# A change to a kernel

A Trainium2 kernel in Tile for eight cores. Each change is traced through the code before it is run; then its result is given, and at the end why.

## The inputs

From the reference program:

~~~python
D_MODEL = 1024
BATCH = 1
SEQ = 512
DEPTH = 2
DEC_BATCH = 1
DEC_SEQ = 512
PAST_LEN = 128
GRID_W = 64
HEAD_DIM = 64
EPS = 1e-6
ATTN_HEADS = 8
ATTN_KV_HEADS = 2
Q_BLOCK = 128
ROPE_THETA = 10000.0
GLA_HEADS = 4
GLA_RANK = 16
GLA_TAU = 16.0
GLA_CHUNK = 64
MLSTM_HEADS = 4
MLSTM_CHUNK = 64
ATTN_W = ATTN_HEADS * HEAD_DIM
KV_W = ATTN_KV_HEADS * HEAD_DIM
GLA_W = GLA_HEADS * HEAD_DIM
MLSTM_W = MLSTM_HEADS * HEAD_DIM
MIX_W = ATTN_W + GLA_W + MLSTM_W
D_FF = 2816
CONV_WIDTH = 3
IN_SPLITS = (ATTN_W, KV_W, KV_W,
             GLA_W, GLA_W, GLA_W, GLA_W, 2 * GLA_RANK,
             MLSTM_W, MLSTM_W, MLSTM_W, MLSTM_W, 4 * MLSTM_HEADS)
IN_DIM = sum(IN_SPLITS)
kernel_name = "hybrid_bidir_encoder_heads"
_drawn_inputs = setup_float32
def setup_float32(seed: int = 0) -> dict:
    key = jax.random.key(0)
    ks = jax.random.split(key, 20)
    f32 = jnp.float32
    nrm = lambda k, shape, scale: scale * jax.random.normal(k, shape, f32)
    gain = lambda k, shape: 1.0 + 0.02 * jax.random.normal(k, shape, f32)
    f_bias = jnp.linspace(3.0, 6.0, MLSTM_HEADS, dtype=f32)
    mlstm_gate_b = jnp.concatenate([nrm(ks[9], (DEPTH, 2, MLSTM_HEADS), 0.1),
                                    f_bias + nrm(ks[10], (DEPTH, 2, MLSTM_HEADS), 0.1)], axis=1)
    return {
        'x_prompt': jax.random.normal(ks[0], (BATCH, SEQ, D_MODEL), f32),
        'x_sample': jax.random.normal(ks[1], (DEC_BATCH, DEC_SEQ, D_MODEL), f32),
        'norm_mix_g': gain(ks[2], (DEPTH, D_MODEL)),
        'w_in': nrm(ks[3], (DEPTH, D_MODEL, IN_DIM), D_MODEL ** -0.5),
        'attn_qn_g': gain(ks[4], (DEPTH, HEAD_DIM)),
        'attn_kn_g': gain(ks[5], (DEPTH, HEAD_DIM)),
        'gla_gate_w2': nrm(ks[6], (DEPTH, 2, GLA_RANK, GLA_W), GLA_RANK ** -0.5),
        'gla_gate_b': nrm(ks[7], (DEPTH, 2, GLA_W), 0.1),
        'gla_norm_g': gain(ks[8], (DEPTH, HEAD_DIM)),
        'mlstm_gate_b': mlstm_gate_b,
        'mlstm_norm_g': gain(ks[11], (DEPTH, HEAD_DIM)),
        'w_out': nrm(ks[12], (DEPTH, MIX_W, D_MODEL), MIX_W ** -0.5),
        'norm_ffn_g': gain(ks[13], (DEPTH, D_MODEL)),
        'w_up': nrm(ks[14], (DEPTH, D_MODEL, 2 * D_FF), D_MODEL ** -0.5),
        'conv_w': nrm(ks[15], (DEPTH, CONV_WIDTH, 2 * D_FF), CONV_WIDTH ** -0.5),
        'conv_b': nrm(ks[16], (DEPTH, 2 * D_FF), 0.02),
        'w_down': nrm(ks[17], (DEPTH, D_FF, D_MODEL), D_FF ** -0.5),
    }
def setup_float32(seed=0):
    import zlib
    import numpy as np
    out = dict(_drawn_inputs(seed))
    spreads = {}
    factors = {'attn_qn_g': 8.0,
     'attn_kn_g': 8.0,
     'gla_gate_b': 2.803,
     'gla_norm_g': 5.219,
     'mlstm_norm_g': 3.19,
     'norm_ffn_g': 2.768,
     'conv_b': 2.809}
    for name, (base, spread) in spreads.items():
        noise = np.random.default_rng([zlib.crc32(name.encode()), seed]).standard_normal(out[name].shape)
        drawn = base * np.exp(spread * noise) if base else spread * noise
        out[name] = jnp.asarray(drawn.astype(out[name].dtype))
    for name, factor in factors.items():
        out[name] = (out[name] * factor).astype(out[name].dtype)
    return out
def setup_inputs():
    return {k: jnp.asarray(v).astype(jnp.bfloat16) for k, v in setup_float32(0).items()}
~~~

## The kernel

This version passes the check below. Parts that the changes do not touch are left out, as marked.

~~~python
import math
import numpy as np
import concourse.bass as bass
from concourse import mybir
from concourse.libnrt import PhysicalAddress, get_dma_mask_from_physical, logical_to_physical_core_id
BF = mybir.dt.bfloat16
F32 = mybir.dt.float32
F16 = mybir.dt.float16
ACT = mybir.ActivationFunctionType
OP = mybir.AluOpType
AX = mybir.AxisListType
ET = mybir.EngineType
EPS = 1e-6
NARM = 512
ds = bass.ds
def input_shard_spec():
    return {}
def _tables():
    r = np.arange(512)
    row, col = (r // 64).astype(np.float32), (r % 64).astype(np.float32)
    inv = np.power(np.float32(10000.0), -np.arange(16, dtype=np.float32) / np.float32(16)).astype(np.float32)
    ang = np.stack([row[:, None] * inv, col[:, None] * inv], axis=1)
    c, s = np.cos(ang), np.sin(ang)
    cc = np.stack([c, c], axis=2).reshape(512, 64)
    ss = np.stack([-s, s], axis=2).reshape(512, 64)
    tok = lambda a: a.reshape(4, 128, 64).transpose(1, 0, 2).reshape(128, 256)
    i = np.arange(128)
    ident = np.eye(128)
    trif = (i[:, None] <= i[None, :]).astype(np.float32)
    trib = (i[:, None] >= i[None, :]).astype(np.float32)
    lo, hi = (i <= 63).astype(np.float32)[:, None], (i > 63).astype(np.float32)[:, None]
    blo, bhi = (i < 63).astype(np.float32)[:, None], (i >= 63).astype(np.float32)[:, None]
    b16 = np.concatenate([ident, trif, trib, -np.ones((128, 128)), trif - lo, trib - bhi, hi, lo, bhi, blo], axis=1).astype(np.float16)
    sel = np.zeros((128, 2), np.float32)
    sel[0, 0] = sel[32, 1] = -1.0
    b32 = np.concatenate([ident, ident[::-1], -trif, -trib, sel], axis=1).astype(np.float32)
    return b16, b32, np.concatenate([tok(cc), tok(ss)], axis=1).astype(np.float32)
def _mates(arm, dists):
    rank = arm.logical % 8
    base = arm.logical - rank
    out = []
    for d in dists:
        lg = base + (rank ^ d)
        ph = logical_to_physical_core_id(lg, arm.node_id_4, trn_type="TRN2")
        out.append((rank ^ d, PhysicalAddress.from_phys(ph), get_dma_mask_from_physical(arm.pa.phys, ph)))
    return rank, out
def _engines(mates, n):
    taken, res = 0, []
    for _, _, m in mates:
        free = [e for e in range(16) if (m & ~taken) >> e & 1][:n]
        assert len(free) == n
        mask = sum(1 << e for e in free)
        taken |= mask
        res.append(mask)
    return res
def kernel(tc, ins, outs):
    nc = tc.nc
    V, S, P, G = nc.vector, nc.scalar, nc.tensor, nc.gpsimd
    pools = [
        tc.tile_pool(name="const", bufs=1),
        tc.tile_pool(name="wts", bufs=1),
        tc.tile_pool(name="wk", bufs=1),
        tc.tile_pool(name="ps", bufs=1, space=bass.MemoryType.PSUM),
    ]
    cp, wp, wk, pp = [p.__enter__() for p in pools]
    def mm(shape=(128, 512), dt=F32):
        return pp.tile(list(shape), dt, name="mm", tag="mm", bufs=5)
    def acc(shape=(128, 512), dt=F32):
        return pp.tile(list(shape), dt, name="acc", tag="acc", bufs=3)
    def after(a, b):
        tc.add_manual_dep(a.ins, b.ins.name, mybir.DependencyInfo(mybir.DependencyClass.Sync, mybir.DependencyReason.DATA), reason="order")
    def table(name, *prev):
        i = S.preload_act_table_set(name)
        for p in prev:
            after(i, p)
        return i
    LNEXP, SILU = "natural_log_exp_and_others", "silu_and_others"
# ... lines 78 to 80 left out
    t16, t32, trope = _tables()
    c16d, c32d = nc.inline_tensor(t16, name="tab16"), nc.inline_tensor(t32, name="tab32")
    roped = nc.inline_tensor(trope, name="tabrope")
    NC16, NC32 = t16.shape[1], t32.shape[1]
    xf = wp.tile([128, 4, 1024], BF, name="xf", tag="WD")
    for arm in tc.SwitchCoreId([ET.Activation], n=128):
        src = ins["x_prompt" if arm.logical % 8 < 4 else "x_sample"][0]
        for T in range(4):
            S.dma_start(out=xf[:, T, :], in_=src[T * 128 : T * 128 + 128, :])
    c16 = cp.tile([128, NC16], F16, name="c16")
    c32 = cp.tile([128, NC32], F32, name="c32")
    grow = cp.tile([32, 128], BF, name="grow")
# ... lines 93 to 95 left out
    W = [dict(), dict()]
    q = nc.sync
    def load_in(l, gate=None):
        d = W[l]
        win = ins["w_in"][l].rearrange("(k p) c -> p k c", p=128)
        d["F"] = wp.tile([128, 8, 384], BF, name="WF", tag="WF")
        d["T"] = wp.tile([128, 8, 512], BF, name="WT", tag="WT")
        d["G"] = wp.tile([128, 8, 16], BF, name="WG", tag="WG")
        d["3"] = wp.tile([128, 8, 36], BF, name="WF3", tag="WF3")
        out = []
        out.append(q.dma_start(out=d["3"][:, :, 0:32], in_=win[:, :, 1792:1824]))
        out.append(q.dma_start(out=d["G"][:], in_=win[:, :, 2848:2864]))
        out.append(q.dma_start(out=d["T"][:, :, 0:128], in_=win[:, :, ds(jS * 128, 128)]))
        for i, e in enumerate((512 + (jS // 2) * 64, 640 + (jS // 2) * 64)):
            out.append(q.dma_start(out=d["T"][:, :, 128 + i * 64 : 192 + i * 64], in_=win[:, :, ds(e, 64)]))
        for i, o in enumerate((1280, 1536, 2592, 2336)):
            out.append(q.dma_start(out=d["T"][:, :, 256 + i * 64 : 320 + i * 64], in_=win[:, :, ds(jS * 64 + o, 64)]))
        for i, o in ((0, 1824), (1, 2080), (2, 768), (4, 1024)):
            out.append(q.dma_start(out=d["F"][:, :, i * 64 : i * 64 + 64], in_=win[:, :, ds(jS * 64 + o, 64)]))
        return out
    def fix_in(l):
        d = W[l]
        gv = d["G"][:].rearrange("p k (g h) -> p k g h", h=4)
        V.tensor_copy(d["3"][:, :, 32:36].unsqueeze(3), gv[:, :, :, ds(jV, 1)])
        G.tensor_copy(d["F"][:, :, 192:256], d["F"][:, :, 128:192])
        G.tensor_copy(d["F"][:, :, 320:384], d["F"][:, :, 256:320])
    def load_mid(l):
        d = W[l]
        d["O"] = wp.tile([128, 8, 1024], BF, name="WO", tag="WO")
        wo = ins["w_out"][l]
        return [
            q.dma_start(out=d["O"][:, 0:8:2, :], in_=wo[0:512, :].rearrange("(s p) c -> p s c", p=128)),
            q.dma_start(out=d["O"][0:64, 1:8:2, :], in_=wo[512:768, :].rearrange("(s p) c -> p s c", p=64)),
            q.dma_start(out=d["O"][64:128, 1:8:2, :], in_=wo[768:1024, :].rearrange("(s p) c -> p s c", p=64)),
        ]
    def load_up(l):
        d = W[l]
        d["U"] = wp.tile([128, 8, 1408], BF, name="WU", tag="WU", bufs=1)
        wu = ins["w_up"][l].rearrange("(k p) c -> p k c", p=128)
        return [
            q.dma_start(out=d["U"][:, :, 0:640], in_=wu[:, :, ds(jS * 704, 640)]),
            q.dma_start(out=d["U"][:, :, 640:1280], in_=wu[:, :, ds(jS * 704 + 2816, 640)]),
            q.dma_start(out=d["U"][:, :, 1280:1344], in_=wu[:, :, ds(jS * 704 + 640, 64)]),
            q.dma_start(out=d["U"][:, :, 1344:1408], in_=wu[:, :, ds(jS * 704 + 640 + 2816, 64)]),
        ]
    def load_dn(l, part):
        d = W[l]
        wd = ins["w_down"][l]
        if part == 0:
            d["D"] = wp.tile([128, 4, 6, 1024], BF, name="WD", tag="WD", bufs=1)
        out = []
        for r in (0, 1) if part == 0 else (2, 3):
            out.append(q.dma_start(out=d["D"][:, r, 0:5, :], in_=wd[r * 704 : r * 704 + 640, :].rearrange("(c p) n -> p c n", p=128)))
        if part == 1:
            out.append(q.dma_start(out=d["D"][0:64, :, 5, :], in_=wd.rearrange("(r f) n -> f r n", r=4)[640:704, :, :]))
        return out
    load_in(0)
    w2 = [cp.tile([96, 128], BF, name=f"w2{l}") for l in range(2)]
# ... lines 154 to 158 left out
    q.dma_start(out=c32[:], in_=c32d[:, :])
    rope = wk.tile([128, 512], F32, name="rope", tag="EB")
    q.dma_start(out=rope[:], in_=roped[:, :])
    gbb = cp.tile([128, 2, 4, 4], BF, name="gbb")
# ... lines 163 to 167 left out
    nrm = cp.tile([128, 4, 2, 64], BF, name="nrm")
    for i, k in enumerate(("attn_qn_g", "attn_kn_g", "gla_norm_g", "mlstm_norm_g")):
        q.dma_start(out=nrm[:, i].rearrange("p l d -> p (l d)"), in_=ins[k][:, :].rearrange("l d -> (l d)").partition_broadcast(128))
    load_mid(0)
    cpr = wk.tile([16, 704], BF, name="cpr", tag="dcl")
    q.dma_start(out=cpr[0:12, :], in_=ins["conv_w"][:, :, :].rearrange("l w (s f) -> (l w s) f", s=2)[:, ds(jS * 704, 704)])
    q.dma_start(out=cpr[12:16, :], in_=ins["conv_b"][:, :].rearrange("l (s f) -> (l s) f", s=2)[:, ds(jS * 704, 704)])
    load_up(0)
    ident, trif, trib, neg1, RF, RB = (c16[:, i * 128 : i * 128 + 128] for i in range(6))
    uF, uB = c16[:, 768:770], c16[:, 770:772]
    cosT = rope[:, 0:256].rearrange("p (t d) -> p t d", t=4)
    sinT = rope[:, 256:512].rearrange("p (t d) -> p t d", t=4)
    id32, rev32, ntf, ntb = (c32[:, i * 128 : i * 128 + 128] for i in range(4))
    sel = c32[:, 512:514]
    eps = cp.tile([128, 1], F32, name="eps")
    V.memset(eps[:], EPS)
    ln8 = cp.tile([128, 1], F32, name="ln8")
    V.memset(ln8[:], -math.log(8.0))
    one = cp.tile([128, 1], F32, name="one")
    V.memset(one[:], 1.0)
    zero = cp.tile([128, 1], F32, name="zero")
    V.memset(zero[:], 0.0)
    identb = cp.tile([128, 128], BF, name="identb")
    V.tensor_copy(identb[:], ident)
    negf = cp.tile([128, 128], F32, name="negf")
    V.memset(negf[:], -1.0)
    cap = []
    for dr, tri in enumerate((trif, trib)):
        c_ = cp.tile([128, 128], BF, name=f"cap{dr}")
# ... lines 197 to 200 left out
    gcol = cp.tile([128, 32], F32, name="gcol")
    V.tensor_copy(gcol[:], gp_[:, 0:32])
    x = wk.tile([128, 1024], F32, name="x")
    HT = wk.tile([128, 4, 8, 128], F16, name="HT")
    AR = wk.tile([128, 4, 6, 128], F16, name="AR")
    MR = AR[:, :, 0:2, :]
    NCH = ((0, 512), (512, 256), (768, 256))
    OUT = [nc.dram_tensor(f"gath{i}", [8, 128, w], BF) for i, (_, w) in enumerate(NCH)]
    MRow = wk.tile([64, 512], F32, name="MRow")
    G.memset(MRow[:], 0.0)
    MNat = wk.tile([64, 512], F32, name="MNat")
    G.memset(MNat[:], 0.0)
    acp = wk.tile([128, 2, 4, 33], F32, name="acp")
    G.memset(acp[:], 0.0)
    ba16 = wk.tile([96, 512], F16, name="ba16")
    G.memset(ba16[:], 0.0)
    G.memset(ba16[64:65, :], 1.0)
    TK = wk.tile([128, 4, 322], F16, name="TK")
    G.memset(TK[:, :, 0:1], 1.0)
    G.memset(TK[:, :, 321:322], 1.0)
    Tb = wk.tile([128, 4, 64], BF, name="Tb")
    G.memset(Tb[:], 0.0)
    NS = 21
# ... lines 224 to 228 left out
    cc = cc_cm.__enter__()
    sems = list(cc.sems)
    def exchange(src, dst, acq):
        sem = sems.pop(0)
        for arm in tc.SwitchCoreId([ET.Pool], n=NARM):
            rank, mates = _mates(arm, range(4))
            cc.remote_dma_fused(
                [
                    bass.RemoteDMATransfer(
                        dma_engine_mask=m,
                        srcs=[src(lg & 3)],
                        dsts=[bass.Dst(dst(rank & 3), rid=pa.rid, pnc=pa.pnc, write_sem=sem.sem)],
                    )
                    for (lg, pa, _), m in zip(mates, _engines(mates, 4))
                ]
            )
        cc.wait_inc(sem, 16, acquire=[acq])
    def normed(src, rstd, gi, put, eng):
        xs = wk.tile([128, 1024], F16, name="xs", tag="xs", bufs=2)
        V.tensor_scalar(xs[:, 0:512], src[:, 0:512], rstd, None, OP.mult)
        if eng == 0:
            S.activation(xs[:, 512:1024], src[:, 512:1024], ACT.Copy, scale=rstd)
        else:
            V.tensor_scalar(xs[:, 512:1024], src[:, 512:1024], rstd, None, OP.mult)
        for h in range(2):
            tp = mm((128, 1024), F16)
            for k in range(4):
                kk = h * 4 + k
                P.transpose(tp[:, k * 128 : k * 128 + 128], xs[:, kk * 128 : kk * 128 + 128], ident)
            tv = tp[:, 0:512].rearrange("p (k t) -> p k t", k=4)
            o = put(h)
            if h == 0:
                V.tensor_tensor(o, tv, gcol[:, gi * 8 : gi * 8 + 4].unsqueeze(2).to_broadcast([128, 4, 128]), OP.mult)
            else:
                for k in range(4):
                    S.activation(o[:, k, :], tv[:, k, :], ACT.Copy, scale=gcol[:, gi * 8 + 4 + k : gi * 8 + 5 + k])
    for T in range(4):
        ss = wk.tile([128, 4], F32, name="ss", bufs=4)
        junk = wk.tile([128, 1024], BF, name="junk", tag="xs", bufs=2)
# ... lines 268 to 273 left out
    def res_norm_gather(gi, yo, first=None):
        ss = wk.tile([128, 4], F32, name="ss", bufs=4)
        junk = wk.tile([128, 1024], BF, name="junk", tag="xs", bufs=2)
        for h in range(2):
            hs = slice(h * 512, h * 512 + 512)
            V.tensor_tensor(x[:, hs], x[:, hs], yo[h][:], OP.add)
            S.activation(junk[:, hs], x[:, hs], ACT.Square, accum_out=ss[:, h : h + 1])
            if h == 0:
                V.tensor_scalar(ss[:, 0:1], ss[:, 0:1], 1.0 / 1024, EPS, OP.mult, OP.add)
        S.activation(ss[:, 2:3], ss[:, 1:2], ACT.Ln, scale=1.0 / 1024, bias=ss[:, 0:1])
        S.activation(ss[:, 3:4], ss[:, 2:3], ACT.Exp, scale=-0.5)
        hT = wk.tile([128, 8, 128], F16, name="hT", tag="eg")
        def put(h):
            return hT[:, h * 4 : h * 4 + 4, :]
        normed(x[:], ss[:, 3:4], gi, put, 0)
        for h in range(2):
            exchange(lambda lg: put(h), lambda r: HT[:, r, h * 4 : h * 4 + 4, :], HT[:, :, h * 4 : h * 4 + 4, :])
    zp = mm((128, 1024), BF)
    for c in range(6):
        n = 128 if c < 5 else 64
        P.transpose(zp[0:n, 16 + c * 16 : 32 + c * 16], cpr[0:16, c * 128 : c * 128 + n], identb[0:16, 0:16])
    cpc = cp.tile([128, 5, 16], F32, name="cpc")
    V.tensor_copy(cpc[:], zp[:, 16:96].rearrange("p (c k) -> p c k", c=5))
    cpt = cp.tile([128, 8], F32, name="cpt")
    V.tensor_copy(cpt[0:64, :], zp[0:64, 96:112:2])
    V.tensor_copy(cpt[64:128, :], zp[0:64, 97:112:2])
    gbh = cp.tile([128, 2, 4], F32, name="gbh")
    V.tensor_copy(gbh[:].unsqueeze(3), gbb[:, :, :, ds(jV, 1)])
    ropeA, ropeB = [], []
    for l in range(2):
        g3 = wk.tile([128, 3, 64], F32, name=f"g3{l}", tag=("qa", "qb")[l])
        G.tensor_scalar(g3[:, 0, :], nrm[:, 0, l, :], 0.125, None, OP.mult)
        G.tensor_scalar(g3[:, 1, :], nrm[:, 0, l, :], 0.125, None, OP.mult)
        G.tensor_copy(g3[:, 2, :], nrm[:, 1, l, :])
        A = cp.tile([128, 4, 3, 64], F16, name=f"ropeA{l}")
        B = cp.tile([128, 4, 3, 64], F16, name=f"ropeB{l}")
        for h in range(3):
            G.tensor_tensor(A[:, :, h, :], cosT, g3[:, h, :].unsqueeze(1).to_broadcast([128, 4, 64]), OP.mult)
            for hf in range(2):
# ... lines 313 to 315 left out
                G.tensor_tensor(o, s_, g_.unsqueeze(1).to_broadcast([128, 4, 2, 16]), OP.mult)
        ropeA.append(A)
        ropeB.append(B)
    def rsqrt_cols(src, n, scale, dt=F32):
        t = wk.tile([128, 16], F32, name="rsq", bufs=3)
        o = wk.tile([128, 16], dt, name=f"rso{n}", bufs=2)
        S.activation(t[:, 0:n], src, ACT.Ln, scale=scale, bias=eps[:])
        S.activation(o[:, 0:n], t[:, 0:n], ACT.Exp, scale=-0.5)
        return o[:, 0:n]
    def bc(ap, n):
        return ap.unsqueeze(ap.ndim).to_broadcast([*ap.shape, n])
    r3 = lambda ap: ap.rearrange("p (r t) -> p r t", r=4)
    def proj(out, w):
        for k in range(8):
            i = P.matmul(r3(out), lhsT=w(k), rhs=HT[:, :, k, :], start=(k == 0), stop=(k == 7))
        return i
    def layer(l):
        d = W[l]
        f3 = mm()
        proj(f3[0:36, :], lambda k: d["3"][:, k, :])
        S.copy(ba16[0:36, :], f3[0:36, :])
        gt_ = mm((128, 1024), F16)
        for T in range(4):
            P.transpose(gt_[:, T * 4 : T * 4 + 4], ba16[32:36, T * 128 : T * 128 + 128], ident[32:36, 32:36])
        zps = mm()
        for T in range(4):
            P.matmul(zps[:, T * 128 : T * 128 + 128], lhsT=ba16[0:65, T * 128 : T * 128 + 128], rhs=w2[l][0:65, :], start=True, stop=True)
        gt = wk.tile([128, 4, 4], F32, name="gt")
        V.tensor_tensor(gt[:], gt_[:, 0:16].rearrange("p (t g) -> p t g", t=4), gbh[:, l, :].unsqueeze(1).to_broadcast([128, 4, 4]), OP.add)
        fp = wk.tile([128, 4, 2], F32, name="fp")
# ... lines 346 to 348 left out
        lf = wk.tile([128, 2, 4], F32, name="lf")
        V.scalar_tensor_tensor(lf[:].rearrange("p d t -> p t d"), gt[:, :, 2:4], 0.0, fp[:], OP.min, OP.subtract)
        cps = mm()
        for dr in range(2):
            o = dr * 4
            P.matmul(cps[:, o : o + 4], lhsT=(ntf, ntb)[dr], rhs=lf[:, dr, :], start=(dr == 0), stop=False)
            for T in (0, 1, 2) if dr == 0 else (1, 2, 3):
                a, b = (T + 1, 4) if dr == 0 else (0, T)
                P.matmul(cps[:, o + a : o + b], lhsT=negf[:], rhs=lf[:, dr, T : T + 1].to_broadcast([128, b - a]), start=False, stop=(dr == 1 and T == 3))
        nF = wk.tile([128, 8], F32, name="nF")
        V.tensor_tensor(acp[:, 0, :, 0], gt[:, :, 0], cps[:, 0:4], OP.add)
        V.tensor_tensor(acp[:, 1, :, 32], gt[:, :, 1], cps[:, 4:8], OP.add)
        V.tensor_copy(nF[:], cps[:, 0:8])
        arow = mm()
        for T in range(4):
            cs = slice(T * 128, T * 128 + 128)
            P.matmul(arow[0:33, cs], lhsT=acp[:, 0, T, :], rhs=id32, start=True, stop=False)
            P.matmul(arow[0:33, cs], lhsT=acp[:, 1, 3 - T, :], rhs=rev32, start=False, stop=True)
        V.tensor_tensor_scan(MRow[0:33, :], arow[0:33, :], zero[0:33, :].to_broadcast([33, 512]), 0.0, OP.max, OP.max)
        S.copy(MNat[32:33, :], MRow[32:33, ::-1])
        mrow = (MRow[0:1, :], MNat[32:33, :])
        lp = wk.tile([128, 512], F32, name="lp")
        ls = wk.tile([128, 4, 128], F16, name="ls")
# ... lines 372 to 375 left out
        QK = wk.tile([128, 4, 192], F16, name="QK")
        sq = wk.tile([128, 4, 192], F16, name="sq")
        ssq = wk.tile([128, 4, 3], F32, name="ssq")
        qa = wk.tile([128, 4, 192], F16, name="qa")
        qb = wk.tile([128, 4, 192], F16, name="qb")
        qr = wk.tile([128, 4, 256], F16, name="qr")
        A2, B2 = ropeA[l][:].rearrange("p t h d -> p t (h d)"), ropeB[l][:].rearrange("p t h d -> p t (h d)")
        h3 = lambda ap: ap.rearrange("p t (h d) -> p t h d", d=64)
        for T in range(4):
# ... lines 385 to 404 left out
        mq = wk.tile([64, 512], F16, name="mq")
        mk = wk.tile([64, 512], F16, name="mk")
# ... lines 407 to 416 left out
        dcl = wk.tile([128, 512], F32, name="dcl")
        V.tensor_scalar(dcl[:], dps[:], 640.0, -640.0, OP.min, OP.max)
        w8 = wk.tile([128, 4, 2], F32, name="w8")
        wd3 = wk.tile([128, 3], F32, name="wd3")
# ... lines 421 to 423 left out
        E1 = wk.tile([128, 512], F32, name="EA")
        E2 = wk.tile([128, 512], F32, name="EB")
        S.activation(E2[:], dcl[:], ACT.Exp, scale=-1.0 / 16)
        S.activation(E1[:], dcl[:], ACT.Exp, scale=1.0 / 16, bias=ln8[:])
        gk_ = mm()
        last_in = proj(gk_[:], lambda k: d["F"][:, k, 256:384])
        gq_ = mm()
        last_in = proj(gq_[:], lambda k: d["F"][:, k, 128:256])
        qe = wk.tile([128, 512], BF, name="qe")
        ke = wk.tile([128, 512], BF, name="ke")
        V.tensor_tensor(ke[:], gk_[:], E2[:], OP.mult)
        V.tensor_tensor(qe[:], gq_[:], E1[:], OP.mult)
        qT = wk.tile([128, 512], F16, name="qT")
        kT = wk.tile([128, 512], F16, name="kT")
        tpq = mm((128, 1024), F16)
        for T in range(4):
# ... lines 440 to 443 left out
        mx = wk.tile([128, 2, 4], F32, name="mx")
        dg = [wk.tile([128, 4, 128], BF, name=f"dg{h}", tag=f"dg{h}") for h in range(2)]
        for h in range(2):
            for T in range(4):
# ... lines 448 to 451 left out
                V.tensor_scalar(dg[h][:, T, :], identb[:], mx[:, h, T : T + 1], None, OP.mult)
        mps = mm()
        for dr in range(2):
            for T in range(4):
                P.matmul(mps[:, dr * 4 + T : dr * 4 + T + 1], lhsT=(MRow, MNat)[dr][0:33, T * 128 : T * 128 + 128], rhs=sel[0:33, dr : dr + 1], start=True, stop=True)
        emn = wk.tile([128, 2, 4], F32, name="emn")
        emf = emn[:].rearrange("p d t -> p (d t)")
        V.tensor_tensor(emf, nF[:], mps[:, 0:8], OP.add)
        S.activation(emf, emf, ACT.Exp)
        Es = []
        for dr in range(2):
            xp_ = mm()
            P.matmul(xp_[:], lhsT=negf[dr * 32 : dr * 32 + 1, :], rhs=mrow[dr], start=True, stop=True)
            xd_ = mm()
            P.matmul(xd_[:], lhsT=negf[dr * 32 : dr * 32 + 1, :], rhs=mrow[dr], start=True, stop=False)
            P.matmul(r3(xd_[:]), lhsT=identb[:], rhs=cap[dr][:].unsqueeze(1).to_broadcast([128, 4, 128]), start=False, stop=True)
            e_ = wk.tile([128, 4, 512], F16, name=f"E{dr}")
            bias = lambda s: acp[:, dr, s, dr * 32 : dr * 32 + 1]
            for s in range(4):
                lo, hi = (s * 128 + 128, 512) if dr == 0 else (0, s * 128)
                if hi > lo:
                    S.activation(e_[:, s, lo:hi], xp_[:, lo:hi], ACT.Exp, bias=bias(s))
            for s in range(4):
                cs = slice(s * 128, s * 128 + 128)
                S.activation(e_[:, s, cs], xd_[:, cs], ACT.Exp, bias=bias(s))
            Es.append(e_)
# ... lines 478 to 483 left out
        MX = wk.tile([128, 4, 256], F16, name="MX")
        for h in range(2):
            pT = []
            for s in range(4):
# ... lines 488 to 490 left out
                P.matmul(sp[:], lhsT=neg1, rhs=dg[h][:].rearrange("p t k -> p (t k)"), start=False, stop=True)
                p_ = wk.tile([128, 512], F16, name="pT", tag="pT", bufs=8)
# ... lines 493 to 498 left out
            rc = wk.tile([128, 4], F32, name="rc", bufs=2)
            V.reciprocal(rc[:], op_[:, :, 0])
            V.tensor_tensor(MX[:, :, h * 64 : h * 64 + 64], op_[:, :, 1:65], bc(rc[:], 64), OP.mult)
        def send_mixed(i):
            mt = mm((128, 1024), F16)
            MXT = wk.tile([128, 4, 128], F16, name="MXT", bufs=2)
            for T in range(4):
                P.transpose(mt[:, T * 128 : T * 128 + 128], MX[:, T, i * 128 : i * 128 + 128], ident)
            V.tensor_copy(MXT[:].rearrange("p t k -> p (t k)"), mt[:, 0:512])
            exchange(lambda lg: MXT[:, lg, :], lambda r: MR[:, r, i, :], MR[:, :, i, :])
# ... lines 509 to 511 left out
        ks = wk.tile([128, 4, 128], BF, name="ks")
# ... lines 513 to 517 left out
        for dr in range(2):
# ... lines 519 to 521 left out
            st = wk.tile([128, 2, 64], F32, name=f"st{dr}")
            V.tensor_scalar(Tb[o, n(1), :], gv[o, n(0), :], w(0), None, OP.mult)
            g1 = wk.tile([128, 3, 64], F32, name=f"gc{dr}")
# ... lines 525 to 531 left out
        for dr, tri in enumerate((trif, trib)):
# ... lines 533 to 537 left out
            a_ = wk.tile([128, 4, 128], BF, name=f"am{dr}")
# ... lines 539 to 546 left out
        eg = wk.tile([128, 4, 128], F32, name="eg", tag="eg")
        gc = wk.tile([128, 4, 128], F16, name="gc")
# ... lines 549 to 552 left out
        gg = wk.tile([128, 4, 64], F32, name="gg")
        G.tensor_tensor(gg[:], gc[:, :, 0:64], nrm[:, 2, l, :].unsqueeze(1).to_broadcast([128, 4, 64]), OP.mult)
        G.tensor_tensor(gg[:], gg[:], eg[:, :, 0:64], OP.mult)
        def headnorm(src, mul, out):
            s2 = wk.tile([128, 4, 64], F32, name="s2", bufs=2)
            s4 = wk.tile([128, 4], F32, name="s4", bufs=2)
            S.activation(s2[:], src, ACT.Square)
            V.tensor_reduce(s4[:], s2[:], AX.X, OP.add)
            r4 = rsqrt_cols(s4[:], 4, 1.0 / 64)
            V.tensor_tensor(s2[:], src, bc(r4, 64), OP.mult)
            V.tensor_tensor(out, s2[:], mul, OP.mult)
        headnorm(go[:], gg[:], MX[:, :, 128:192])
        hf = wk.tile([128, 4, 64], F32, name="hf", tag="dg0")
        hsum = wk.tile([128, 4, 64], F32, name="hsum", tag="dg1")
        for dr in range(2):
# ... lines 568 to 572 left out
            dn = wk.tile([128, 4], F32, name="dn", bufs=2)
# ... lines 574 to 591 left out
        def up(c0, pw):
            u = mm()
            i = proj(u[:], lambda k: d["U"][:, k, c0 : c0 + 128])
            y = wk.tile([128, 512], F16, name="y", tag="pT", bufs=8)
            S.activation(y[:], u[:], ACT.Identity, scale=pw(1), bias=pw(3))
            V.scalar_tensor_tensor(y[:, 1:512], u[:, 0:511], pw(0), y[:, 1:512], OP.mult, OP.add)
            V.scalar_tensor_tensor(y[:, 0:511], u[:, 1:512], pw(2), y[:, 0:511], OP.mult, OP.add)
            return y, i
        def par(c, s):
            def f(i):
                k = l * 6 + i * 2 + s if i < 3 else 12 + l * 2 + s
                return cpc[:, c, k : k + 1]
            return f
        def part(i):
            k = l * 3 + i if i < 3 else 6 + l
            return cpt[:, k : k + 1]
        marks = []
        for c in range(6):
            if c % 2 == 0:
                AT = wk.tile([128, 4, 2, 128], F16, name="AT", tag=("lp", "dcl", "EA")[c // 2])
# ... lines 612 to 617 left out
            else:
                yg, i = up(1280, part)
                yv = wk.tile([64, 512], F16, name="yvt", tag="pT", bufs=8)
# ... lines 621 to 623 left out
            sg = wk.tile([128, 512], F16, name="sg", tag="pT", bufs=8)
# ... lines 625 to 632 left out
            if c == 0:
                first = load_dn(l, 1)
                after(first[0], i)
                if l == 0:
                    load_in(1)
        if l == 0:
            table(LNEXP, silu)
        order = [(r, c) for c in range(6) for r in range(4)]
        def down(i, out, c0, w):
            r, c = order[i]
            n = 128 if c < 5 else 64
            return P.matmul(out, lhsT=AR[0:n, r, c, :], rhs=d["D"][0:n, r, c, c0 : c0 + w], start=(i == 0), stop=(i == len(order) - 1))
        if l == 0:
# ... lines 646 to 651 left out
            o_ = load_mid(1)
            after(o_[0], mark)
# ... lines 654 to 656 left out
        for ci, (c0, w) in enumerate(NCH):
# ... lines 658 to 660 left out
            xo = wk.tile([128, 512], BF, name="xo", bufs=3)
# ... lines 662 to 679 left out
    fin = []
    load_dn(0, 0)
    layer(0)
    ups = load_up(1)
    load_dn(1, 0)
    layer(1)
    with tc.If(nc.partition_id() == 0):
        for ci, (c0, w) in enumerate(NCH):
            cc.wait_inc(fin[ci], 64, acquire=[OUT[ci][:]])
            for b in range(2):
                nc.sync.dma_start(
# ... lines 691 to 696 left out
~~~

## The check

Each version is built for the chip and then run in the instruction-level simulator with its race detector on. The run must end, and the outputs must be finite and agree with the reference within bounds. A version can fail by a data race, a semaphore race, a deadlock, NaN or inf, wrong values, a read of memory that it has not written, or a refusal by the build. The simulator fills memory that was never written with NaN and refuses most reads of bytes that still belong to an earlier tile. Tile gives a tile its slot at its first write; tiles of one tag take their slots in the order in which the code first writes them, while other ready work may be reordered; a deadlock over slots is found when the kernel is built. The race detector takes semaphore waits and drains, with what follows from them, as order. Queue order serves between TensorE's matmuls and transposes, except in the row-tile case below; on another engine it does not order a compute instruction's write after an earlier compute instruction's read, whatever the distance. It also counts as data races, when nothing orders them, two engines on one PSUM bank and 32-partition quadrant, reads included; two matmuls from different row tiles of one tiling mode into one bank and quadrant; and two Pool instructions in which different Q7 cores both read or both write the same 16 partitions, the cores being counted from each operand's start partition. A wait on an engine's compute instruction covers its earlier compute instructions. Most reads of SBUF or PSUM bytes last written under another tensor's name are refused, padding included.

## Change 1, to the kernel above

~~~diff
--- before.py
+++ after.py
@@ -30,11 +30,8 @@
     trib = (i[:, None] >= i[None, :]).astype(np.float32)
     lo, hi = (i <= 63).astype(np.float32)[:, None], (i > 63).astype(np.float32)[:, None]
     blo, bhi = (i < 63).astype(np.float32)[:, None], (i >= 63).astype(np.float32)[:, None]
-    b16 = np.concatenate([ident, trif, trib, -np.ones((128, 128)), trif - lo, trib - bhi, hi, lo, bhi, blo], axis=1).astype(np.float16)
-    sel = np.zeros((128, 2), np.float32)
-    sel[0, 0] = sel[32, 1] = -1.0
-    b32 = np.concatenate([ident, ident[::-1], -trif, -trib, sel], axis=1).astype(np.float32)
-    return b16, b32, np.concatenate([tok(cc), tok(ss)], axis=1).astype(np.float32)
+    b16 = np.concatenate([ident, trif, trib, np.ones((128, 128)), trif - lo, trib - bhi, hi, lo, bhi, blo, ident[::-1]], axis=1).astype(np.float16)
+    return b16, np.concatenate([tok(cc), tok(ss)], axis=1).astype(np.float32)
 def _mates(arm, dists):
     rank = arm.logical % 8
     base = arm.logical - rank
@@ -69,6 +66,9 @@
         return pp.tile(list(shape), dt, name="acc", tag="acc", bufs=3)
     def after(a, b):
         tc.add_manual_dep(a.ins, b.ins.name, mybir.DependencyInfo(mybir.DependencyClass.Sync, mybir.DependencyReason.DATA), reason="order")
+    def gate(dmas, b):
+        for i in dmas:
+            after(i, b)
     def table(name, *prev):
         i = S.preload_act_table_set(name)
         for p in prev:
@@ -78,17 +78,16 @@
     table(LNEXP)
     jS = nc.sync.snap(nc.sync.partition_id() % 4)
     jV = nc.vector.snap(nc.vector.partition_id() % 4)
-    t16, t32, trope = _tables()
-    c16d, c32d = nc.inline_tensor(t16, name="tab16"), nc.inline_tensor(t32, name="tab32")
+    t16, trope = _tables()
+    c16d = nc.inline_tensor(t16, name="tab16")
     roped = nc.inline_tensor(trope, name="tabrope")
-    NC16, NC32 = t16.shape[1], t32.shape[1]
+    NC16 = t16.shape[1]
     xf = wp.tile([128, 4, 1024], BF, name="xf", tag="WD")
     for arm in tc.SwitchCoreId([ET.Activation], n=128):
         src = ins["x_prompt" if arm.logical % 8 < 4 else "x_sample"][0]
         for T in range(4):
             S.dma_start(out=xf[:, T, :], in_=src[T * 128 : T * 128 + 128, :])
     c16 = cp.tile([128, NC16], F16, name="c16")
-    c32 = cp.tile([128, NC32], F32, name="c32")
     grow = cp.tile([32, 128], BF, name="grow")
     nc.sync.dma_start(out=grow[0:16, :], in_=ins["norm_mix_g"][:, :].rearrange("l (k p) -> (l k) p", p=128))
     nc.sync.dma_start(out=grow[16:32, :], in_=ins["norm_ffn_g"][:, :].rearrange("l (k p) -> (l k) p", p=128))
@@ -98,7 +97,7 @@
     def load_in(l, gate=None):
         d = W[l]
         win = ins["w_in"][l].rearrange("(k p) c -> p k c", p=128)
-        d["F"] = wp.tile([128, 8, 384], BF, name="WF", tag="WF")
+        d["F"] = wp.tile([128, 8, 256], BF, name="WF", tag="WF")
         d["T"] = wp.tile([128, 8, 512], BF, name="WT", tag="WT")
         d["G"] = wp.tile([128, 8, 16], BF, name="WG", tag="WG")
         d["3"] = wp.tile([128, 8, 36], BF, name="WF3", tag="WF3")
@@ -110,15 +109,13 @@
             out.append(q.dma_start(out=d["T"][:, :, 128 + i * 64 : 192 + i * 64], in_=win[:, :, ds(e, 64)]))
         for i, o in enumerate((1280, 1536, 2592, 2336)):
             out.append(q.dma_start(out=d["T"][:, :, 256 + i * 64 : 320 + i * 64], in_=win[:, :, ds(jS * 64 + o, 64)]))
-        for i, o in ((0, 1824), (1, 2080), (2, 768), (4, 1024)):
+        for i, o in ((0, 1824), (1, 2080), (2, 768), (3, 1024)):
             out.append(q.dma_start(out=d["F"][:, :, i * 64 : i * 64 + 64], in_=win[:, :, ds(jS * 64 + o, 64)]))
         return out
     def fix_in(l):
         d = W[l]
         gv = d["G"][:].rearrange("p k (g h) -> p k g h", h=4)
         V.tensor_copy(d["3"][:, :, 32:36].unsqueeze(3), gv[:, :, :, ds(jV, 1)])
-        G.tensor_copy(d["F"][:, :, 192:256], d["F"][:, :, 128:192])
-        G.tensor_copy(d["F"][:, :, 320:384], d["F"][:, :, 256:320])
     def load_mid(l):
         d = W[l]
         d["O"] = wp.tile([128, 8, 1024], BF, name="WO", tag="WO")
@@ -156,7 +153,6 @@
         for n in range(2):
             q.dma_start(out=w2[l][16 * n : 16 * n + 16, n * 64 : n * 64 + 64], in_=ins["gla_gate_w2"][l, n, :, ds(jS * 64, 64)])
             q.dma_start(out=w2[l][64:65, n * 64 : n * 64 + 64], in_=ins["gla_gate_b"][l, n : n + 1, ds(jS * 64, 64)])
-    q.dma_start(out=c32[:], in_=c32d[:, :])
     rope = wk.tile([128, 512], F32, name="rope", tag="EB")
     q.dma_start(out=rope[:], in_=roped[:, :])
     gbb = cp.tile([128, 2, 4, 4], BF, name="gbb")
@@ -173,12 +169,11 @@
     q.dma_start(out=cpr[0:12, :], in_=ins["conv_w"][:, :, :].rearrange("l w (s f) -> (l w s) f", s=2)[:, ds(jS * 704, 704)])
     q.dma_start(out=cpr[12:16, :], in_=ins["conv_b"][:, :].rearrange("l (s f) -> (l s) f", s=2)[:, ds(jS * 704, 704)])
     load_up(0)
-    ident, trif, trib, neg1, RF, RB = (c16[:, i * 128 : i * 128 + 128] for i in range(6))
+    ident, trif, trib, ones16, RF, RB = (c16[:, i * 128 : i * 128 + 128] for i in range(6))
     uF, uB = c16[:, 768:770], c16[:, 770:772]
     cosT = rope[:, 0:256].rearrange("p (t d) -> p t d", t=4)
     sinT = rope[:, 256:512].rearrange("p (t d) -> p t d", t=4)
-    id32, rev32, ntf, ntb = (c32[:, i * 128 : i * 128 + 128] for i in range(4))
-    sel = c32[:, 512:514]
+    rev16 = c16[:, 772:900]
     eps = cp.tile([128, 1], F32, name="eps")
     V.memset(eps[:], EPS)
     ln8 = cp.tile([128, 1], F32, name="ln8")
@@ -189,8 +184,13 @@
     V.memset(zero[:], 0.0)
     identb = cp.tile([128, 128], BF, name="identb")
     V.tensor_copy(identb[:], ident)
-    negf = cp.tile([128, 128], F32, name="negf")
-    V.memset(negf[:], -1.0)
+    sel = cp.tile([128, 2], BF, name="sel")
+    V.memset(sel[:], 0.0)
+    nsel = [cp.tile([128, 128], BF, name=f"nsel{dr}") for dr in range(2)]
+    for dr in range(2):
+        V.memset(sel[dr * 32 : dr * 32 + 1, dr : dr + 1], 1.0)
+        V.memset(nsel[dr][:], 0.0)
+        V.memset(nsel[dr][dr * 32 : dr * 32 + 1, :], -1.0)
     cap = []
     for dr, tri in enumerate((trif, trib)):
         c_ = cp.tile([128, 128], BF, name=f"cap{dr}")
@@ -206,12 +206,12 @@
     MR = AR[:, :, 0:2, :]
     NCH = ((0, 512), (512, 256), (768, 256))
     OUT = [nc.dram_tensor(f"gath{i}", [8, 128, w], BF) for i, (_, w) in enumerate(NCH)]
-    MRow = wk.tile([64, 512], F32, name="MRow")
+    MRow = wk.tile([128, 512], BF, name="MRow")
+    MNat = wk.tile([128, 512], BF, name="MNat")
+    acp = wk.tile([128, 2, 4, 33], BF, name="acp")
+    G.memset(acp[:], 0.0)
     G.memset(MRow[:], 0.0)
-    MNat = wk.tile([64, 512], F32, name="MNat")
     G.memset(MNat[:], 0.0)
-    acp = wk.tile([128, 2, 4, 33], F32, name="acp")
-    G.memset(acp[:], 0.0)
     ba16 = wk.tile([96, 512], F16, name="ba16")
     G.memset(ba16[:], 0.0)
     G.memset(ba16[64:65, :], 1.0)
@@ -288,34 +288,37 @@
         normed(x[:], ss[:, 3:4], gi, put, 0)
         for h in range(2):
             exchange(lambda lg: put(h), lambda r: HT[:, r, h * 4 : h * 4 + 4, :], HT[:, :, h * 4 : h * 4 + 4, :])
-    zp = mm((128, 1024), BF)
-    for c in range(6):
-        n = 128 if c < 5 else 64
-        P.transpose(zp[0:n, 16 + c * 16 : 32 + c * 16], cpr[0:16, c * 128 : c * 128 + n], identb[0:16, 0:16])
-    cpc = cp.tile([128, 5, 16], F32, name="cpc")
-    V.tensor_copy(cpc[:], zp[:, 16:96].rearrange("p (c k) -> p c k", c=5))
-    cpt = cp.tile([128, 8], F32, name="cpt")
-    V.tensor_copy(cpt[0:64, :], zp[0:64, 96:112:2])
-    V.tensor_copy(cpt[64:128, :], zp[0:64, 97:112:2])
     gbh = cp.tile([128, 2, 4], F32, name="gbh")
     V.tensor_copy(gbh[:].unsqueeze(3), gbb[:, :, :, ds(jV, 1)])
     ropeA, ropeB = [], []
     for l in range(2):
+        R = V if l == 0 else G
         g3 = wk.tile([128, 3, 64], F32, name=f"g3{l}", tag=("qa", "qb")[l])
-        G.tensor_scalar(g3[:, 0, :], nrm[:, 0, l, :], 0.125, None, OP.mult)
-        G.tensor_scalar(g3[:, 1, :], nrm[:, 0, l, :], 0.125, None, OP.mult)
-        G.tensor_copy(g3[:, 2, :], nrm[:, 1, l, :])
+        R.tensor_scalar(g3[:, 0, :], nrm[:, 0, l, :], 0.125, None, OP.mult)
+        R.tensor_scalar(g3[:, 1, :], nrm[:, 0, l, :], 0.125, None, OP.mult)
+        R.tensor_copy(g3[:, 2, :], nrm[:, 1, l, :])
         A = cp.tile([128, 4, 3, 64], F16, name=f"ropeA{l}")
         B = cp.tile([128, 4, 3, 64], F16, name=f"ropeB{l}")
         for h in range(3):
-            G.tensor_tensor(A[:, :, h, :], cosT, g3[:, h, :].unsqueeze(1).to_broadcast([128, 4, 64]), OP.mult)
+            R.tensor_tensor(A[:, :, h, :], cosT, g3[:, h, :].unsqueeze(1).to_broadcast([128, 4, 64]), OP.mult)
             for hf in range(2):
                 o = B[:, :, h, :].rearrange("p t (a e f) -> p t a e f", a=2, e=2)[:, :, :, hf, :]
                 s_ = sinT.rearrange("p t (a e f) -> p t a e f", a=2, e=2)[:, :, :, hf, :]
                 g_ = g3[:, h, :].rearrange("p (a e f) -> p a e f", a=2, e=2)[:, :, 1 - hf, :]
-                G.tensor_tensor(o, s_, g_.unsqueeze(1).to_broadcast([128, 4, 2, 16]), OP.mult)
+                R.tensor_tensor(o, s_, g_.unsqueeze(1).to_broadcast([128, 4, 2, 16]), OP.mult)
         ropeA.append(A)
         ropeB.append(B)
+    def conv_params():
+        zp = mm((128, 1024), BF)
+        for c in range(6):
+            n = 128 if c < 5 else 64
+            P.transpose(zp[0:n, 16 + c * 16 : 32 + c * 16], cpr[0:16, c * 128 : c * 128 + n], identb[0:16, 0:16])
+        cpc = cp.tile([128, 5, 16], F32, name="cpc")
+        V.tensor_copy(cpc[:], zp[:, 16:96].rearrange("p (c k) -> p c k", c=5))
+        cpt = cp.tile([128, 8], F32, name="cpt")
+        V.tensor_copy(cpt[0:64, :], zp[0:64, 96:112:2])
+        V.tensor_copy(cpt[64:128, :], zp[0:64, 97:112:2])
+        return cpc, cpt
     def rsqrt_cols(src, n, scale, dt=F32):
         t = wk.tile([128, 16], F32, name="rsq", bufs=3)
         o = wk.tile([128, 16], dt, name=f"rso{n}", bufs=2)
@@ -332,7 +335,9 @@
     def layer(l):
         d = W[l]
         f3 = mm()
-        proj(f3[0:36, :], lambda k: d["3"][:, k, :])
+        start = proj(f3[0:36, :], lambda k: d["3"][:, k, :])
+        if l == 1:
+            gate(load_up(1) + load_dn(1, 0), start)
         S.copy(ba16[0:36, :], f3[0:36, :])
         gt_ = mm((128, 1024), F16)
         for T in range(4):
@@ -346,27 +351,28 @@
         S.activation(fp[:], gt[:, :, 2:4], ACT.Abs)
         S.activation(fp[:], fp[:], ACT.Exp, scale=-1.0)
         S.activation(fp[:], fp[:], ACT.Ln, bias=one[:])
-        lf = wk.tile([128, 2, 4], F32, name="lf")
+        lf = wk.tile([128, 2, 4], F16, name="lf")
         V.scalar_tensor_tensor(lf[:].rearrange("p d t -> p t d"), gt[:, :, 2:4], 0.0, fp[:], OP.min, OP.subtract)
         cps = mm()
         for dr in range(2):
             o = dr * 4
-            P.matmul(cps[:, o : o + 4], lhsT=(ntf, ntb)[dr], rhs=lf[:, dr, :], start=(dr == 0), stop=False)
+            P.matmul(cps[:, o : o + 4], lhsT=(trif, trib)[dr], rhs=lf[:, dr, :], start=(dr == 0), stop=False)
             for T in (0, 1, 2) if dr == 0 else (1, 2, 3):
                 a, b = (T + 1, 4) if dr == 0 else (0, T)
-                P.matmul(cps[:, o + a : o + b], lhsT=negf[:], rhs=lf[:, dr, T : T + 1].to_broadcast([128, b - a]), start=False, stop=(dr == 1 and T == 3))
-        nF = wk.tile([128, 8], F32, name="nF")
-        V.tensor_tensor(acp[:, 0, :, 0], gt[:, :, 0], cps[:, 0:4], OP.add)
-        V.tensor_tensor(acp[:, 1, :, 32], gt[:, :, 1], cps[:, 4:8], OP.add)
-        V.tensor_copy(nF[:], cps[:, 0:8])
+                P.matmul(cps[:, o + a : o + b], lhsT=ones16, rhs=lf[:, dr, T : T + 1].to_broadcast([128, b - a]), start=False, stop=(dr == 1 and T == 3))
+        Fc = wk.tile([128, 2, 4], F32, name="Fc")
+        acol = wk.tile([128, 2, 4], F32, name="acol")
+        V.tensor_copy(Fc[:].rearrange("p d t -> p (d t)"), cps[:, 0:8])
+        V.tensor_tensor(acol[:], gt[:, :, 0:2].rearrange("p t d -> p d t"), Fc[:], OP.subtract)
+        V.tensor_copy(acp[:, 0, :, 0], acol[:, 0, :])
+        V.tensor_copy(acp[:, 1, :, 32], acol[:, 1, :])
         arow = mm()
         for T in range(4):
             cs = slice(T * 128, T * 128 + 128)
-            P.matmul(arow[0:33, cs], lhsT=acp[:, 0, T, :], rhs=id32, start=True, stop=False)
-            P.matmul(arow[0:33, cs], lhsT=acp[:, 1, 3 - T, :], rhs=rev32, start=False, stop=True)
+            P.matmul(arow[0:33, cs], lhsT=acp[:, 0, T, :], rhs=ident, start=True, stop=False)
+            P.matmul(arow[0:33, cs], lhsT=acp[:, 1, 3 - T, :], rhs=rev16, start=False, stop=True)
         V.tensor_tensor_scan(MRow[0:33, :], arow[0:33, :], zero[0:33, :].to_broadcast([33, 512]), 0.0, OP.max, OP.max)
         S.copy(MNat[32:33, :], MRow[32:33, ::-1])
-        mrow = (MRow[0:1, :], MNat[32:33, :])
         lp = wk.tile([128, 512], F32, name="lp")
         ls = wk.tile([128, 4, 128], F16, name="ls")
         S.activation(lp[:], zps[:], ACT.Abs)
@@ -421,18 +427,46 @@
         V.tensor_copy(w8[:].rearrange("p c e -> p (c e)"), wps[:, 0:8])
         V.tensor_tensor(wd3[:], w8[:, 0:3, 0], w8[:, 1:4, 1], OP.add)
         S.activation(wd3[:], wd3[:], ACT.Exp, scale=1.0 / 16)
-        E1 = wk.tile([128, 512], F32, name="EA")
-        E2 = wk.tile([128, 512], F32, name="EB")
-        S.activation(E2[:], dcl[:], ACT.Exp, scale=-1.0 / 16)
-        S.activation(E1[:], dcl[:], ACT.Exp, scale=1.0 / 16, bias=ln8[:])
-        gk_ = mm()
-        last_in = proj(gk_[:], lambda k: d["F"][:, k, 256:384])
-        gq_ = mm()
-        last_in = proj(gq_[:], lambda k: d["F"][:, k, 128:256])
+        EA = wk.tile([128, 512], F32, name="EA")
+        EB = wk.tile([128, 512], F32, name="EB")
+        S.activation(EB[:], dcl[:], ACT.Exp, scale=-1.0 / 16)
+        S.activation(EA[:], dcl[:], ACT.Exp, scale=1.0 / 16, bias=ln8[:])
+        f1 = mm()
+        last_in = proj(f1[:], lambda k: d["F"][:, k, 128:256])
+        gq2 = wk.tile([128, 512], F16, name="gq2", tag="sq")
+        gk2 = wk.tile([128, 512], F16, name="gk2", tag="qb")
+        for o in (0, 64):
+            S.copy(gk2[o : o + 64, :], f1[64:128, :])
+            S.copy(gq2[o : o + 64, :], f1[0:64, :])
         qe = wk.tile([128, 512], BF, name="qe")
         ke = wk.tile([128, 512], BF, name="ke")
-        V.tensor_tensor(ke[:], gk_[:], E2[:], OP.mult)
-        V.tensor_tensor(qe[:], gq_[:], E1[:], OP.mult)
+        V.tensor_tensor(ke[:], gk2[:], EB[:], OP.mult)
+        V.tensor_tensor(qe[:], gq2[:], EA[:], OP.mult)
+        mps = mm()
+        for dr in range(2):
+            for T in range(4):
+                P.matmul(mps[:, dr * 4 + T : dr * 4 + T + 1], lhsT=(MRow, MNat)[dr][:, T * 128 : T * 128 + 128], rhs=sel[:, dr : dr + 1], start=True, stop=True)
+        emn = wk.tile([128, 2, 4], F32, name="emn")
+        emf = emn[:].rearrange("p d t -> p (d t)")
+        V.tensor_tensor(emf, Fc[:].rearrange("p d t -> p (d t)"), mps[:, 0:8], OP.add)
+        S.activation(emf, emf, ACT.Exp, scale=-1.0)
+        Es = []
+        for dr in range(2):
+            xp_ = mm()
+            P.matmul(xp_[:], lhsT=nsel[dr][:], rhs=(MRow, MNat)[dr][:], start=True, stop=True)
+            xd_ = mm()
+            P.matmul(xd_[:], lhsT=nsel[dr][:], rhs=(MRow, MNat)[dr][:], start=True, stop=False)
+            P.matmul(r3(xd_[:]), lhsT=identb[:], rhs=cap[dr][:].unsqueeze(1).to_broadcast([128, 4, 128]), start=False, stop=True)
+            e_ = wk.tile([128, 4, 512], F16, name=f"E{dr}")
+            bias = lambda s: acol[:, dr, s : s + 1]
+            for s in range(4):
+                lo, hi = (s * 128 + 128, 512) if dr == 0 else (0, s * 128)
+                if hi > lo:
+                    S.activation(e_[:, s, lo:hi], xp_[:, lo:hi], ACT.Exp, bias=bias(s))
+            for s in range(4):
+                cs = slice(s * 128, s * 128 + 128)
+                S.activation(e_[:, s, cs], xd_[:, cs], ACT.Exp, bias=bias(s))
+            Es.append(e_)
         qT = wk.tile([128, 512], F16, name="qT")
         kT = wk.tile([128, 512], F16, name="kT")
         tpq = mm((128, 1024), F16)
@@ -449,32 +483,7 @@
                 sp = mm()
                 P.matmul(sp[:], lhsT=qT[hs, T * 128 : T * 128 + 128], rhs=kT[hs, :], start=True, stop=True)
                 V.reduce_max(mx[:, h, T : T + 1], sp[:], axis=AX.X)
-                V.tensor_scalar(dg[h][:, T, :], identb[:], mx[:, h, T : T + 1], None, OP.mult)
-        mps = mm()
-        for dr in range(2):
-            for T in range(4):
-                P.matmul(mps[:, dr * 4 + T : dr * 4 + T + 1], lhsT=(MRow, MNat)[dr][0:33, T * 128 : T * 128 + 128], rhs=sel[0:33, dr : dr + 1], start=True, stop=True)
-        emn = wk.tile([128, 2, 4], F32, name="emn")
-        emf = emn[:].rearrange("p d t -> p (d t)")
-        V.tensor_tensor(emf, nF[:], mps[:, 0:8], OP.add)
-        S.activation(emf, emf, ACT.Exp)
-        Es = []
-        for dr in range(2):
-            xp_ = mm()
-            P.matmul(xp_[:], lhsT=negf[dr * 32 : dr * 32 + 1, :], rhs=mrow[dr], start=True, stop=True)
-            xd_ = mm()
-            P.matmul(xd_[:], lhsT=negf[dr * 32 : dr * 32 + 1, :], rhs=mrow[dr], start=True, stop=False)
-            P.matmul(r3(xd_[:]), lhsT=identb[:], rhs=cap[dr][:].unsqueeze(1).to_broadcast([128, 4, 128]), start=False, stop=True)
-            e_ = wk.tile([128, 4, 512], F16, name=f"E{dr}")
-            bias = lambda s: acp[:, dr, s, dr * 32 : dr * 32 + 1]
-            for s in range(4):
-                lo, hi = (s * 128 + 128, 512) if dr == 0 else (0, s * 128)
-                if hi > lo:
-                    S.activation(e_[:, s, lo:hi], xp_[:, lo:hi], ACT.Exp, bias=bias(s))
-            for s in range(4):
-                cs = slice(s * 128, s * 128 + 128)
-                S.activation(e_[:, s, cs], xd_[:, cs], ACT.Exp, bias=bias(s))
-            Es.append(e_)
+                V.tensor_scalar(dg[h][:, T, :], identb[:], mx[:, h, T : T + 1], -1.0, OP.mult, OP.mult)
         for s in range(4):
             sp = mm()
             P.matmul(sp[:], lhsT=mk[:, s * 128 : s * 128 + 128], rhs=mq[:], start=True, stop=True)
@@ -488,7 +497,7 @@
                 hs = slice(h * 64, h * 64 + 64)
                 sp = mm()
                 P.matmul(sp[:], lhsT=kT[hs, s * 128 : s * 128 + 128], rhs=qT[hs, :], start=True, stop=False)
-                P.matmul(sp[:], lhsT=neg1, rhs=dg[h][:].rearrange("p t k -> p (t k)"), start=False, stop=True)
+                P.matmul(sp[:], lhsT=ones16, rhs=dg[h][:].rearrange("p t k -> p (t k)"), start=False, stop=True)
                 p_ = wk.tile([128, 512], F16, name="pT", tag="pT", bufs=8)
                 S.activation(p_[:], sp[:], ACT.Exp)
                 pT.append(p_)
@@ -589,6 +598,9 @@
                 for s in range(4):
                     P.matmul(yo[n][:], lhsT=MR[:, s, i, :], rhs=d["O"][:, s * 2 + i, n * 512 : n * 512 + 512], start=(i == 0 and s == 0), stop=(i == 1 and s == 3))
         res_norm_gather(2 + l, yo)
+        if l == 0:
+            convp.extend(conv_params())
+        cpc, cpt = convp
         def up(c0, pw):
             u = mm()
             i = proj(u[:], lambda k: d["U"][:, k, c0 : c0 + 128])
@@ -631,10 +643,9 @@
                     AR[:, :, c - 1 : c + 1, :],
                 )
             if c == 0:
-                first = load_dn(l, 1)
-                after(first[0], i)
-                if l == 0:
-                    load_in(1)
+                gate(load_dn(l, 1), i)
+            if c == 2 and l == 0:
+                gate(load_in(1), i)
         if l == 0:
             table(LNEXP, silu)
         order = [(r, c) for c in range(6) for r in range(4)]
@@ -649,8 +660,7 @@
                     m = down(i, yd[h][:], h * 512, 512)
                 if i == 16:
                     mark = m
-            o_ = load_mid(1)
-            after(o_[0], mark)
+            gate(load_mid(1), mark)
             fix_in(1)
             res_norm_gather(1, yd)
             return
@@ -677,11 +687,9 @@
                         )
                     ]
                 )
-    fin = []
+    fin, convp = [], []
     load_dn(0, 0)
     layer(0)
-    ups = load_up(1)
-    load_dn(1, 0)
     layer(1)
     with tc.If(nc.partition_id() == 0):
         for ci, (c0, w) in enumerate(NCH):
~~~

### Trace

1. Hunks in order.
- `_tables`: drops `b32`; `b16` gets `np.ones`, and `ident[::-1]` is appended at columns 772:900.
- `gate` is added; `c32` and its DMA go.
- `load_in`: F shrinks 384 to 256 columns, k goes to block 3; `fix_in` loses two Pool copies.
- `ones16`, `rev16`, `sel` and `nsel` replace `neg1`, `rev32`, the fp32 `sel` and `negf`.
- `MRow`, `MNat` become [128, 512] BF; `acp` becomes BF.
- `zp`, `cpc`, `cpt` move into `conv_params()`, called in `layer(0)` after `res_norm_gather(2 + l, yo)`.
- Layer 0's rope tables move to the Vector engine.
- `load_up(1)` and `load_dn(1, 0)` move into `layer(1)`, gated on `start`.
- `lf` is F16, `Fc` and `acol` replace `nF`.
- `f1`, `gq2` (tag sq), `gk2` (tag qb) replace `gk_`, `gq_`; the `Es` block is hoisted.
- `dg` carries the minus sign.
- `load_dn(l, 1)`, `load_in(1)`, `load_mid(1)` are gated list-wide.

2. Table columns. Six blocks of 128 fill 0:768, then `hi, lo, bhi, blo` fill 768:772, and the reversed identity 772:900. `rev16 = c16[:, 772:900]` matches. `NC16` is taken from the shape, so the tile grows to 900 columns. Closed.

3. Signs of the gate sums. Before, `ntf` and `negf` gave `cps` = -F and `acp` = i + (-F). Now `trif` and `ones16` give F, and `acol` is `gt - Fc`, again i - F. `emn` was exp(-F - M); now it is F + M under `scale=-1.0`. `dg` holds -mx on the diagonal and `ones16` sums it, where `neg1` summed +mx. All agree.

4. Does bf16 for M break the stabiliser? The scan rounds M once into `MRow`, and `MNat` copies row 32 reversed. `sel` (1.0) and `nsel` (-1.0) carry those same rounded numbers into `mps`, `xp_` and `xd_`. Numerator, denominator and floor therefore share one M, which cancels. An error of 2^-8 of M changes the exponentials only in common. No wrong value follows. Whether the builder objects to a bf16 scan output, the Trainium skill does not say; the scan operator is a max.

5. Rows read by the K = 128 matmuls. `MRow[:, T*128 ...]` reads all 128 partitions. Rows 0 to 32 come from the scan, 33 to 127 from `G.memset(MRow[:], 0.0)`. `MNat` has row 32 from the copy and zeros elsewhere. `sel` and `nsel` get a full memset before their single rows, at partitions 0 and 32. No unwritten byte is read here.

6. `f1`. With F blocks 2 = q (768) and 3 = k (1024), columns 128:256 give rows 0:63 = q and 64:127 = k. For `o` = 0 and 64, `gk2` takes `f1[64:128]` and `gq2` takes `f1[0:64]`. Both halves are filled before `ke` and `qe` read them. The four copies read PSUM on the Scalar engine, which is allowed. `gq2` needs 1024 bytes in tag sq, whose tile is 4*192*2 = 1536; `gk2` likewise in qb. The last printed-order users of `sq` and `qb` are in left-out lines.

7. Gated loads. `after(a, b)` makes a wait for b, as `table` uses it. `gate(load_up(1) + load_dn(1, 0), start)` waits for layer 1's first projection, which needs `load_in(1)`, `fix_in(1)` and HT. Those SP transfers are issued earlier, at `c == 2` of layer 0. Slots WU and WD were last read in layer 0. No cycle in these.

8. `conv_params` reads `cpr`. Who holds its slot? The unchanged line is `cpr = wk.tile([16, 704], BF, name="cpr", tag="dcl")`, in pool `wk` with `bufs=1`. Its two DMAs write it during setup, so it owns the single dcl slot from then on. Its only printed readers are the six `P.transpose(zp[0:n, ...], cpr[0:16, ...], ...)`. Before the change these came ahead of `layer(0)`, so the slot came free before `dcl = wk.tile([128, 512], F32, name="dcl")` was first written.

9. Now the same for the changed order, first trip, l = 0. `V.tensor_scalar(dcl[:], dps[:], 640.0, -640.0, OP.min, OP.max)` is the first write of the second tile of tag dcl. It has to wait for `cpr` to be released, and release depends on every accessor of `cpr`. The transposes in `conv_params` are accessors, and they stand after `res_norm_gather(2 + l, yo)`. So `dcl` waits for those six transposes.

10. Could the transposes run ahead, since their inputs are only `cpr` and `identb`? They write `zp = mm((128, 1024), BF)`, tag mm with 5 slots. Tiles of one tag are first written in code order. Just before `zp` in that order stand the two `tp = mm((128, 1024), F16)` of `normed`, called inside `res_norm_gather(2, yo)`. So `zp` cannot be first written before `tp`.

11. What does `tp` need? It transposes `xs`, scaled from `x`, which has added `yo`. `yo` comes from `MR` and `d["O"]`, and `MR` arrives by `exchange` from `MXT`, transposed from `MX`. `MX[:, :, 128:192]` is written by `headnorm(go[:], gg[:], ...)`, the GLA output. That path's printed inputs are `qe` and `ke`, made from `EA` and `EB`, which are `S.activation(EB[:], dcl[:], ACT.Exp, ...)` and its fellow. Part of `go` is in left-out lines. The mm order also offers a second, fully structural tie: the mm tiles between `dcl` and `zp` that consume `qe` or `ke` must be written first.

12. The ring closes: `dcl` first write → release of `cpr` → transposes into `zp` → `tp` written first → `x` → `MX` → `qe`/`ke` → `EA`/`EB` → `dcl`. Reordering of ready work cannot break it, because no member is ready. Five mm slots do not help, as the obstacle is the order of first writes and the single dcl slot. On layer 1 nothing would be repeated, but layer 0 is never passed.

13. Remaining places. Rope tables for l = 0 on the Vector engine read `nrm` and `rope` in SBUF, starting at partition 0, legal. `rope` holds tag EB until both layers' tables are built; those are emitted before `layer(0)` and need nothing from it, so `EB` only waits a while. `convp` is bound before `layer(0)` is called, so `convp.extend` and the unpack of `cpc, cpt` work. The hoisted `Es` uses `acol`, `cap` and the bf16 rows, all written earlier.

14. Weighing. Arithmetic, tables and operand legality hold on the printed lines. A refusal over the bf16 scan is a small unknown. The slot cycle through tag dcl holds on every schedule and is met when the slots are laid out at build. The forecast is a deadlock found by the build.

Verdict before the run: it deadlocks (chance of passing: 4 in 100).

### Result

The version deadlocked.

~~~text
concourse.bass_interp.DeadlockException: Deadlock detected!
Tile dcl_1022 (needed by I-1023, InstTensorScalarPtr from kernel.py::424) is waiting for a slot of tag 'dcl' (without tag= or offset=, a tile's tag is its name) of pool 'wk' (bufs=1); all of that tag's slots are held by cpr_672.
If the tiles on a line above must be live at the same time, raise bufs= for their tag or give some of them another tag.
Core 0, ins I-1031, InstActivation from kernel.py::432 deadlocked waiting for instruction I-1023, InstTensorScalarPtr from kernel.py::424 to complete in instruction I-1031
Core 0, ins I-1032, InstActivation from kernel.py::433 deadlocked waiting for instruction I-1023, InstTensorScalarPtr from kernel.py::424 to complete in instruction I-1032
Core 0, ins I-1050, InstTensorTensor from kernel.py::443 deadlocked waiting for instruction I-1031, InstActivation from kernel.py::432 to complete in instruction I-1050
Core 0, ins I-1051, InstTensorTensor from kernel.py::444 deadlocked waiting for instruction I-1032, InstActivation from kernel.py::433 to complete in instruction I-1051
Core 0, ins I-1236, InstMatmult from kernel.py::520 deadlocked waiting for instruction I-1050, InstTensorTensor from kernel.py::443 to complete in instruction I-1236
Core 0, ins I-1237, InstMatmult from kernel.py::520 deadlocked waiting for instruction I-1050, InstTensorTensor from kernel.py::443 to complete in instruction I-1237
Core 0, ins I-1237, InstMatmult from kernel.py::520 deadlocked waiting for instruction I-1236, InstMatmult from kernel.py::520 to start in instruction I-1237
Core 0, ins I-1238, InstMatmult from kernel.py::520 deadlocked waiting for instruction I-1236, InstMatmult from kernel.py::520 to start in instruction I-1238
Core 0, ins I-1238, InstMatmult from kernel.py::520 de
~~~

## Trying a fix

Steps 8 to 12 found it: `cpr_672` holds the one slot of tag `dcl`, and `dcl_1022`, first written by I-1023, waits for it. The printed message is cut. Giving `cpr` its own slot breaks the ring and keeps `conv_params()` at its new, late place.

~~~diff
--- before.py
+++ after.py
@@ -166,5 +166,5 @@
         q.dma_start(out=nrm[:, i].rearrange("p l d -> p (l d)"), in_=ins[k][:, :].rearrange("l d -> (l d)").partition_broadcast(128))
     load_mid(0)
-    cpr = wk.tile([16, 704], BF, name="cpr", tag="dcl")
+    cpr = wk.tile([16, 704], BF, name="cpr")
     q.dma_start(out=cpr[0:12, :], in_=ins["conv_w"][:, :, :].rearrange("l w (s f) -> (l w s) f", s=2)[:, ds(jS * 704, 704)])
     q.dma_start(out=cpr[12:16, :], in_=ins["conv_b"][:, :].rearrange("l (s f) -> (l s) f", s=2)[:, ds(jS * 704, 704)])
~~~

`dcl` then waits only for the `dcl` and `AT` tiles, whose readers come earlier in each trip. The own slot costs 1408 bytes per partition; dropping `c32` frees 2056 and the narrower `WF` 2048, well above what the change adds, so space should hold. The deadlock may have hidden a numerical fault from bf16 `MRow` and `acp` or a race around the gated loads; the printed lines show neither. Chance of passing: 84 in 100.

The patched version passed the check.

The pass confirms that the cycle ran through the slot of tag `dcl` and that space suffices with a separate `cpr` tile. The patch cures the fault and keeps the late `conv_params()`; it gives up only the shared bytes. "whose readers come earlier in each trip" is false: `dcl` of layer 1 waits for `AT` of layer 0, read in the trip before. The patched version was not run on a chip.

## Why change 1 failed

The deciding rule comes from the check: tiles of one tag are first written in code order, and a tile gets its slot at its first write. With `bufs=1` the next tile of the tag waits until every accessor of the one before is done. Before the change the transposes of `cpr` stood ahead of `layer(0)` and waited for nothing made there. The build stops while the instructions are being ordered, so no program exists and nothing reaches a chip.

The trace in hindsight. Steps 8 to 12 decided it, and they hold. Step 4 is false where it says that the scan rounds M: `acp` is already BF, so the rounding happens in the copies into `acp`, and the scan's max only passes the rounded numbers on. Its conclusion stands, since `mps`, `xp_` and `xd_` still share one M. Step 11 left part of the path to `go` to left-out lines; the message's matmults waiting on I-1050, the write of `ke`, support a path from `ke`, though their own line is among those left out. The pass of the patched version settles step 4's doubt over the bf16 scan, as far as build and simulator go, and step 6's unseen users of `sq` and `qb`.

To carry over. When a tile's last reader is moved later in the code, check which tag its slot belongs to: in a one-slot tag, the next tile of that tag must not feed anything that the moved reader waits for, the order of first writes of its output tag included.
